# A change to a kernel

A Trainium2 kernel in raw Bass. Each change is traced through the code before it is run; then its result is given, and at the end why.

## The inputs

From the reference program:

~~~python
D_MODEL = 1024
BATCH = 1
SEQ = 128
DEPTH = 2
DEC_BATCH = 1
DEC_SEQ = 256
PAST_LEN = 128
F32 = jnp.float32
GRID_W = 64
BLOCK = 128
ROPE_BASE = 10000.0
NEG = -1e30
LN_EPS = 1e-5
RMS_EPS = 1e-6
HY_W = 256
HY_BANDS = 16
HY_EMB = 1 + 2 * HY_BANDS
HY_FFN = 64
HY_SIN_FREQ = 1.0
HY_FAST_DECAY = 0.3
HY_SLOW_DECAY = 1.5
HY_TARGET = 1e-2
WIN_HEADS = 4
WIN_KV_HEADS = 2
WIN_HD = 64
WINDOW = 128
RET_HEADS = 4
RET_DK = 64
RET_DV = 128
MLA_HEADS = 4
MLA_Q_LORA = 256
MLA_KV_LORA = 128
MLA_NOPE = 64
MLA_ROPE = 32
MLA_V = 64
N_EXPERTS = 16
N_GROUPS = 4
TOP_K = 2
D_EXPERT = 256
ROUTE_SCALE = 2.5
N_BRANCH = 4
ALPHA = (2.0 * DEPTH) ** 0.25
BETA = (8.0 * DEPTH) ** -0.25
COL_SIZES = (3 * HY_W,
             WIN_HEADS * WIN_HD, WIN_KV_HEADS * WIN_HD, WIN_KV_HEADS * WIN_HD,
             RET_HEADS * RET_DK, RET_HEADS * RET_DK, RET_HEADS * RET_DV, RET_HEADS * RET_DV,
             MLA_Q_LORA, MLA_KV_LORA, MLA_ROPE,
             N_BRANCH * D_MODEL)
~~~

The reference program's inputs, by name, type and shape:

~~~text
x_prompt: float32 [1, 128, 1024]
x_sample: float32 [1, 256, 1024]
cache_win_k: float32 [1, 2, 128, 2, 64]
cache_win_v: float32 [1, 2, 128, 2, 64]
cache_mla_ckv: float32 [1, 2, 128, 128]
cache_mla_krope: float32 [1, 2, 128, 32]
state_ret_fwd: float32 [1, 2, 4, 64, 128]
state_ret_bwd: float32 [1, 2, 4, 64, 128]
c: float32 [1, 1024]
c_ctx: float32 [1024]
w_ada: float32 [2, 1024, 6144]
b_ada: float32 [2, 6144]
w_in: float32 [2, 1024, 7328]
hy_conv_w: float32 [2, 3, 768]
hy_conv_b: float32 [2, 768]
hy_w1: float32 [2, 33, 64]
hy_b1: float32 [2, 64]
hy_w2: float32 [2, 64, 64]
hy_b2: float32 [2, 64]
hy_w3: float32 [2, 64, 1024]
hy_bias: float32 [2, 2, 256]
win_sink: float32 [2, 4]
ret_decay_fwd: float32 [2, 4]
ret_decay_bwd: float32 [2, 4]
mla_q_norm: float32 [2, 256]
mla_kv_norm: float32 [2, 128]
mla_w_uq: float32 [2, 256, 384]
mla_w_ukv: float32 [2, 128, 512]
w_br_a: float32 [2, 256, 1024]
w_br_b: float32 [2, 256, 1024]
w_br_c: float32 [2, 512, 1024]
w_br_d: float32 [2, 256, 1024]
w_out: float32 [2, 1024, 1024]
ln1_g: float32 [2, 1024]
ln1_b: float32 [2, 1024]
ln2_g: float32 [2, 1024]
ln2_b: float32 [2, 1024]
router_w: float32 [1024, 16]
router_b: float32 [16]
moe_w_gate: float32 [2, 16, 1024, 256]
moe_w_up: float32 [2, 16, 1024, 256]
moe_w_down: float32 [2, 16, 256, 1024]
~~~

## The kernel

This version passes the check below. Parts that the changes do not touch are left out, as marked.

~~~python
import math
from contextlib import ExitStack
import numpy as np
import concourse.bass as bass
from concourse import mybir
F32 = mybir.dt.float32
F32R = mybir.dt.float32r
BF16 = mybir.dt.bfloat16
ALU = mybir.AluOpType
ACT = mybir.ActivationFunctionType
AX = mybir.AxisListType
P = 128
D = 1024
DT = D // P
DEPTH = 2
LP, LS = 128, 256
TOK = LP + LS
NT = TOK // P
GRID_W = 64
SEG = ((0, LP), (LP, TOK))
HYC = 256
BANDS, HY_FFN = 16, 64
HY_EMB = 1 + 2 * BANDS
HEADS = 4
WIN_HD = 64
NOPE, ROPE, MV = 64, 32, 64
QK = NOPE + ROPE
DV = 128
N_EXPERTS, N_GROUPS, D_EXPERT = 16, 4, 256
EPG = N_EXPERTS // N_GROUPS
ROUTE_SCALE = 2.5
ALPHA = (2.0 * DEPTH) ** 0.25
LN_EPS, RMS_EPS = 1e-5, 1e-6
NEG = -1e30
TWO_PI_A = 6.28125
TWO_PI_B = 2.0 * math.pi - TWO_PI_A
ROUND = 1.5 * 2.0 ** 23
PI_BELOW = 3.1415925
SLOTS = 6
MIX_SLOTS = 4
SPLIT_SLOTS = 3
OUT_HELD = 4
BANKS = 8
ADA_UNITS = 4
ADA_BLOCKS = 6 * D // (ADA_UNITS * P)
ADA_FIRST = 2 * D // (ADA_UNITS * P)
FT = 3
GROUP = 32
GROUPS = P // GROUP
def reader(unit):
    if unit.startswith("ada"):
        n = int(unit[3:])
        return f"a{n // ADA_UNITS}" if n % ADA_UNITS == ADA_UNITS - 1 else None
    if unit.startswith("out"):
        return f"out{NT - 1}1" if unit == f"out{DT - 1}" else None
    if unit.startswith("br"):
        return unit[:3] + "3"
    if unit[:2] in ("rv", "rg", "cq", "ck"):
        n = int(unit[2])
        return None if n % 2 == 0 else unit[:2] + (str(n // 2) if unit[0] == "r" else "") + str(NT - 1)
    if unit == "krope":
        return "krp"
    if unit[0] == "g" and unit[1:].isdigit():
        return "gate" + unit[1:]
    return unit
def gate(d, b):
    return (f"gate{d}{b}", [f"g{d}{b}"], [f"gate{d}{b}"])
def ada(n):
    return (f"a{n}", [f"ada{ADA_UNITS * n + i}" for i in range(ADA_UNITS)], [f"a{n}"])
def mod(n):
    return (f"m{n}", [], [f"m{n}"])
def stages():
    s = [ada(0), ada(1), ada(2), ada(3), mod(0), mod(1), mod(2), mod(3),
         ("hT", [], [f"hT{d}" for d in range(DT)]),
         ("fil1", [], ["fil1"]),
         ("hy", [f"hy{i}" for i in range(6)], [f"hy{i}" for i in range(6)]),
         ("fil2", [], ["fil2"]),
         ("rk", ["rk0", "rk1"], ["rk0", "rk1"]),
         ("rq", ["rq0", "rq1"], ["rq0", "rq1"]),
         ("fil3", [], [f"fil3{t}{o}" for t in range(FT) for o in range(2)]),
         ("vT", [], [f"vT{t}" for t in range(NT)]),
         ("rv0", ["rv0", "rv1"], [f"rv0{t}" for t in range(NT)]),
# ... lines 83 to 87 left out
         ("rg1", ["rg2", "rg3"], [f"rg1{t}" for t in range(NT)]),
         ("uT", [], [f"uT{t}" for t in range(NT)]),
         ("wq", ["wq0", "wq1"], ["wq0", "wq1"]),
         ("wk", ["wk"], ["wk"]),
         ("U1", [], [f"U1{f}" for f in range(FT)])]
    for h in range(HEADS):
        s += [(f"ra{h}", [], [f"ra{h}a", f"ra{h}b"])]
        s += [gate(0, h)]
        s += [(f"ro{h}", [], [f"ro{h}"])]
    s += [("yu", [], ["yu0", "yu1"]),
          ("kr", [], ["kr"]),
          ("qkrot", [], ["pq", "pk"]),
          ("kBo", [], ["kBo"]),
          ada(4),
          ("cq", ["cq0", "cq1"], [f"cq{t}" for t in range(NT)]),
          mod(4),
          ("ck", ["ck0", "ck1"], [f"ck{t}" for t in range(NT)]),
          ("krp", ["krope"], ["krp"]),
          ("rs", [], ["rsf", "rsb"])]
    for t in range(NT):
        s += [(f"sB{t}", [], [f"sB{t}{h}" for h in range(HEADS)])]
        if t == 1:
            s += [("dT", [], ["cqT0", "cqT1", "ckT", "krO"])]
        s += [[gate(1, 0)], [gate(1, 1), gate(1, 2)], [gate(1, 3), gate(2, 0)]][t] + [ada(5 + t)]
        s += [(f"pB{t}", [], [f"pB{t}{h}" for h in range(HEADS)]), mod(5 + t), (f"oB{t}", [], [f"oB{t}"])]
    s += [("qD", [], [f"qD{h}" for h in range(HEADS)]),
          ("rK", [], ["rK"]),
          ("kD", [], [f"kD{h}" for h in range(HEADS)]),
          ("vD", [], ["vD0", "vD1"]),
          ("rD", [], ["rD0", "rD1"]),
          ada(8), mod(8)]
    for t in range(NT):
        s += [(f"sD{t}", [], [f"sD{t}{h}" for h in range(HEADS)])]
        s += [[gate(2, 1), gate(2, 2)], [gate(2, 3), gate(3, 0)], [gate(3, 1), gate(3, 2)]][t] + [ada(9 + t)]
        s += [(f"pD{t}", [], [f"pD{t}{h}" for h in range(HEADS)]), mod(9 + t), (f"oD{t}", [], [f"oD{t}"])]
    s += [gate(3, 3),
          ("ycT", [], [f"ycT{k}" for k in range(4)]),
          ]
    for d in range(DT):
        if d >= 4:
            s += [gate(d, b) for b in range(4)]
        s += [(f"br{d}", [f"br{d}a", f"br{d}b"], [f"br{d}{b}" for b in range(4)])]
    s += [("g1", [], [f"g1{c}{h}" for c in range(2) for h in range(2)]),
          ("out", [f"out{k}" for k in range(DT)], [f"out{t}{h}" for t in range(NT) for h in range(2)]),
          ("g2", [], [f"g2{c}{h}" for c in range(2) for h in range(2)]),
          ("h2T", [], [f"h2T{d}" for d in range(DT)]),
          ("rt", [], ["rt"]),
# ... lines 135 to 137 left out
UNITS = [u for _, us, _ in stages() for u in us]
JOBS = [j for _, _, js in stages() for j in js]
UNIT_AT = {u: i for i, u in enumerate(UNITS)}
UNITS_BEFORE = [len(UNITS[s::MIX_SLOTS]) if s < MIX_SLOTS else 0 for s in range(SLOTS)]
UNITS_LAYER = [n + N_EXPERTS for n in UNITS_BEFORE]
MOE_SLOT = [(MIX_SLOTS + j) % SLOTS for j in range(SLOTS)]
IN_UNITS = ([f"hy{i}" for i in range(6)] + ["rk0", "rk1", "rq0", "rq1"] + [f"rv{i}" for i in range(4)]
            + [f"rg{i}" for i in range(4)] + ["wq0", "wq1", "wk", "cq0", "cq1", "ck0", "ck1", "krope"]
            + [f"g{d}{b}" for d in range(DT) for b in range(4)])
SPLIT_UNITS = [u for u in UNITS if u in IN_UNITS]
HALF_UNITS = [u for u in SPLIT_UNITS if reader(u) is None]
ITEMS = [i for n, us, _ in stages() if us for i in ([n] if n[0] == "a" else us)]
SPLIT_AHEAD = {ITEMS[i - 1]: u for i, u in enumerate(ITEMS) if u in SPLIT_UNITS and i and u != SPLIT_UNITS[0]}
SUM_JOBS = [f"sum{t}{h}" for t in range(NT) for h in range(2)]
JOB_AT = {j: i for i, j in enumerate(JOBS)}
JOBS_BEFORE = [len(JOBS[b::BANKS]) for b in range(BANKS)]
assert JOB_AT["cbT"] % BANKS > 1
GATE_BANK, UP_BANK, SUM_BANK = 0, 1, 2
JOBS_LAYER = [n + (2 * N_EXPERTS if b < SUM_BANK else 1) for b, n in enumerate(JOBS_BEFORE)]
JOB_AT |= {j: BANKS * JOBS_BEFORE[SUM_BANK + n] + SUM_BANK + n for n, j in enumerate(SUM_JOBS)}
PARTS = [("conv_w", 18), ("conv_b", 6), ("hy_bias", 4), ("hy_b1", 1), ("hy_b2", 1), ("hy_w1", HY_FFN),
         ("hy_w2", HY_FFN), ("decay", 12), ("q_norm", 2), ("b_ada", 48), ("sink", HEADS), ("kv_norm", 128),
         ("s0f", 2 * DV), ("s0b", 2 * DV), ("ctx_k", LP), ("ctx_v", 2 * WIN_HD), ("ctx_ckv", LP), ("ctx_kr", LP),
         ("w_uq", 2 * HEADS * QK), ("w_ukv", HEADS * (NOPE + MV))]
PART_AT = {}
_at = 0
for _n, _w in PARTS:
    PART_AT[_n] = (_at, _w)
    _at += _w
N_PARAM = _at
CONSTS = [("fwd_s", 2 * 2 * LS), ("fwd_p", 2 * LP), ("inv_s", 2 * 2 * LS), ("inv_p", 2 * LP), ("zT", TOK),
# ... lines 169 to 171 left out
CONST_AT = {}
_at = 0
for _n, _w in CONSTS:
    CONST_AT[_n] = (_at, _w)
    _at += _w
N_CONST = _at
def shape_constants():
    c = {}
    def dft(L):
        w = np.pi * (np.arange(L) + 0.5) / L
        a = np.arange(L)[:, None] * w[None, :]
        return np.cos(a), np.sin(a)
    def by_tile(a):
        return a.reshape(-1, P, a.shape[1]).transpose(1, 0, 2)
# ... lines 186 to 205 left out
    def swap(n, half):
        m = np.zeros((n, n))
        for i in range(n):
            j = i + half if (i // half) % 2 == 0 else i - half
            m[j, i] = 1.0
        return m
    def rope(rot):
        nf = rot // 4
        inv = np.float32(10000.0) ** (-np.arange(nf, dtype=np.float32) / nf)
        row = np.repeat(np.arange(LS // GRID_W, dtype=np.float32), GRID_W)
        col = np.tile(np.arange(GRID_W, dtype=np.float32), LS // GRID_W)
        ang = np.concatenate([row[:, None] * inv, col[:, None] * inv], -1)
        co, si = np.cos(ang).T, np.sin(ang).T
        return np.concatenate([co, co], 0), np.concatenate([-si, si], 0)
# ... lines 220 to 224 left out
    c["cos_b"], c["sin_b"] = np.tile(cb, (2, 1)), np.tile(sb, (2, 1))
# ... lines 226 to 237 left out
    for n, w in (("row_sel", 2), ("expert_sel", N_EXPERTS)):
        c[n] = np.tile(np.eye(GROUP)[:, :w], (GROUPS, 1))
    block = np.concatenate([np.asarray(c[n], np.float32).reshape(P, w) for n, w in CONSTS], 1)
# ... lines 241 to 243 left out
def build(nc, x_in, cond, units_ada, units_in, units_br, units_out, units_moe, params, hy_w3, ln_rows, router_w,
          router_b, consts, dist, hy_decay, y_prompt, y_sample, new_k, new_v, new_ckv, new_krope, new_rf, new_rb):
    x_dram = nc.dram_tensor("x_of_layer", [P, NT, D], F32, kind="Internal").ap()
    comb_dram = nc.dram_tensor("combine_rows", [N_EXPERTS, TOK], F32, kind="Internal").ap()
    with ExitStack() as ctx:
        def sb(name, shape):
            return ctx.enter_context(nc.sbuf_tensor(name, shape, F32))
        def raw_sem(name):
            return ctx.enter_context(nc.semaphore(name))
        psum = ctx.enter_context(nc.psum_tensor("psum", [P, BANKS, 512], F32))
# ... lines 254 to 256 left out
        X = sb("X", [P, NT, D])
        hT_at = nc.sbuf_base
        sb("hT", [P, DT, TOK])
# ... lines 260 to 267 left out
        R1 = sb("R1", [P, 10752])
        GR = sb("GR", [P, 6144])
        RE = sb("RE", [P, 3328])
# ... lines 271 to 293 left out
        def split(name, *shape):
            t = nc.alloc_sbuf_tensor_at(name, [P, *shape], F32R, offset=split_at[0])
            split_at[0] += 4 * int(np.prod(shape))
            assert split_at[0] <= mixers_end
            return t
# ... lines 299 to 307 left out
        def region(t, at, *shape):
            n = int(np.prod(shape))
            v = t[:, at:at + n]
            if len(shape) == 2:
                return v.rearrange("p (a b) -> p a b", a=shape[0])
            if len(shape) == 3:
                return v.rearrange("p (a b c) -> p a b c", a=shape[0], b=shape[1])
            return v
        def part(name):
            a, w = PART_AT[name]
            return prm[:, a:a + w]
        def const(name):
            a, w = CONST_AT[name]
            return cst[:, a:a + w]
        Kc, Ks = region(R1, 0, FT, 512), region(R1, 1536, FT, 512)
        zc = region(R1, 3072, 6, TOK)
        U = region(R1, 5376, FT, 2, HYC)
# ... lines 325 to 334 left out
        qD = region(R1, 2784, HEADS, TOK)
        kD = region(R1, 4320, HEADS, 512)
# ... lines 337 to 351 left out
        E = region(RE, 0, HEADS, 4, P)
        AT = region(RE, 2048, 2, 640)
        dst = region(RE, 2048, 6, P)
        S = region(RE, 0, HEADS, TOK)
        PT = region(RE, 1536, HEADS, TOK)
# ... lines 357 to 360 left out
        ycT = rv[:, :, :].rearrange("p a b -> p (a b)")[:, 0:4 * TOK].rearrange("p (a b) -> p a b", a=4)
        ident = const("ident")
        uq = part("w_uq").rearrange("p (a b) -> p a b", a=2)
        ukv = part("w_ukv").rearrange("p (a b) -> p a b", a=HEADS)
        comb = region(R1, 7680, NT, N_EXPERTS)
        combT = region(R1, 7680 + 64, TOK)
        scores = region(R1, 7680 + 512, NT * N_GROUPS, EPG)
        kout = region(R1, 9216, P)
        fc = region(RE, TOK, TOK)
        sqj = region(RE, 2048, 256)
        upd = region(RE, 0, 2, 512)
        mod_rows = ([region(R1, 512 * n, 512) for n in range(ADA_FIRST)]
                    + [region(R1, 9472 + 512 * (n % 2), 512) for n in range(ADA_FIRST, ADA_BLOCKS)])
        rows = region(R1, 7680 + 1024, 640)
        rt_rows = region(R1, 9472, TOK)
        comb_rows = comb_dram.rearrange("(a b) (c n) -> a b c n", b=2, c=1)
        slot_loaded = [raw_sem(f"slot_loaded{s}") for s in range(SLOTS)]
        layer_free = raw_sem("layer_free")
        filled = [raw_sem(f"bank_filled{b}") for b in range(BANKS)]
        drained = [raw_sem(f"bank_drained{b}") for b in range(BANKS)]
        zeros = ctx.enter_context(nc.sbuf_tensor("zeros", [P, 512], BF16))
        per_layer = {}
        def sem(name, increments):
            s = raw_sem(name)
            per_layer[name] = increments
            return s
        def nth(l, s, k):
            return l * per_layer[s.name] + k
# ... lines 389 to 465 left out
        def settle(eng):
            eng.sem_inc(settled, 1)
        def bank(job):
            return JOB_AT[job] % BANKS
        def filling(l, job):
            return l * JOBS_LAYER[bank(job)] + JOB_AT[job] // BANKS + 2
        def draining(l, job):
            return l * JOBS_LAYER[bank(job)] + JOB_AT[job] // BANKS + 1
        def slot_of(unit):
            return UNIT_AT[unit] % MIX_SLOTS
        def loading(l, unit):
            s = slot_of(unit)
            return l * (16 * UNITS_LAYER[s]) + 16 * (UNIT_AT[unit] // MIX_SLOTS + 1)
        def wait_read(eng, l, u):
            if (job := reader(u)) is not None:
                eng.wait_ge(filled[bank(job)], filling(l, job))
                psum[:, bank(job), :]
            elif u.startswith("ada"):
                n = int(u[3:])
                eng.wait_ge(ada_used, nth(l, ada_used, (ADA_UNITS - 1) * (n // ADA_UNITS) + n % ADA_UNITS + 1))
            elif u in HALF_UNITS:
                eng.wait_ge(half_used, nth(l, half_used, HALF_UNITS.index(u) + 1))
            else:
                eng.wait_ge(out_used, nth(l, out_used, int(u[3:]) + 1))
        block = ctx.enter_context(nc.Block())
        @block.sync
        def _(sp):
# ... lines 493 to 497 left out
            def source(l, u):
                if u.startswith("ada"):
                    return units_ada[l, int(u[3:])]
                if u.startswith("br"):
                    return units_br[l, 2 * int(u[2]) + "ab".index(u[3])]
                if u.startswith("out"):
                    return units_out[l, int(u[3:])]
                return units_in[l, IN_UNITS.index(u)]
            def slot(s):
                return ring[:, s, :, :].rearrange("p a b -> p (a b)")
            with sp.Fori(0, DEPTH) as l:
                for i, u in enumerate(UNITS):
                    s = i % MIX_SLOTS
                    if i >= MIX_SLOTS:
                        wait_read(sp, l, UNITS[i - MIX_SLOTS])
                    else:
                        sp.wait_ge(w_lo_ready, nth(l, w_lo_ready, MOE_SLOT.index(s) + 1))
                    src = source(l, u)
                    sp.dma_start(slot(s)[:, 0:src.shape[1]], src).then_inc(slot_loaded[s], 16)
# ... lines 517 to 534 left out
        def _(pe):
# ... lines 536 to 581 left out
            def turn_rows(job, parts):
                pe.wait_ge(drained[bank(job)], draining(l, job))
                o = psum[:, bank(job), :]
                at = 0
                for a in parts:
                    n, m = a.shape[0], a.shape[1]
                    i = nc.tensor.transpose(o[0:m, at:at + n], a, ident[0:n, 0:n])
                    at += n
                i.then_inc(filled[bank(job)], 1)
            def do_gate(d, b):
                project(f"g{d}{b}", f"gate{d}{b}")
# ... lines 593 to 633 left out
            def modulation_columns(n):
                pe.wait_ge(mod_rows_ready, nth(l, mod_rows_ready, n + 1))
                pe.wait_ge(drained[bank(f"m{n}")], draining(l, f"m{n}"))
                o = psum[:, bank(f"m{n}"), :]
                for j in range(ADA_UNITS):
                    i = mm(o[:, 2 * j:2 * j + 2], mod_rows[n][:, j * P:(j + 1) * P], const("row_sel"),
                           start=True, stop=True)
                i.then_inc(filled[bank(f"m{n}")], 1)
            def rows_of(job, col, ready):
                pe.wait_ge(mod_ready, nth(l, mod_ready, ready))
                for c in range(2):
                    for h in range(2):
                        pe.wait_ge(drained[bank(f"{job}{c}{h}")], draining(l, f"{job}{c}{h}"))
                        o = psum[:, bank(f"{job}{c}{h}"), :]
                        for d in range(4):
                            i = mm(o[:, d * P:(d + 1) * P],
                                   modT[:, col + 4 * h + d, c:c + 1].to_broadcast([P, P]), ident, start=True, stop=True)
                        i.then_inc(filled[bank(f"{job}{c}{h}")], 1)
# ... lines 652 to 668 left out
            def attend_turn(n, t):
                pe.wait_ge(prob_ready, nth(l, prob_ready, (0 if n == "B" else 3) + t + 1))
                for h in range(HEADS):
                    turn_rows(f"p{n}{t}{h}", [S[:, h, c * P:(c + 1) * P] for c in range(1 if t == 0 else 3)])
# ... lines 673 to 692 left out
            for name, us, js in stages():
# ... lines 694 to 777 left out
                elif name.startswith("ro"):
# ... lines 779 to 784 left out
                    A = AT[:, h % 2, :]
# ... lines 786 to 827 left out
                elif name == "qD":
                    pe.wait_ge(dT_ready, nth(l, dT_ready, 3))
                    for h in range(HEADS):
                        pe.wait_ge(drained[bank(f"qD{h}")], draining(l, f"qD{h}"))
                        o = psum[:, bank(f"qD{h}"), :]
                        for k in range(2):
                            i = mm(o[0:QK, 0:TOK], uq[:, k, h * QK:(h + 1) * QK], cqT[:, k, :],
                                   start=k == 0, stop=k == 1)
                        i.then_inc(filled[bank(f"qD{h}")], 1)
                elif name == "rK":
                    pe.wait_ge(krr_ready, nth(l, krr_ready, 1))
# ... lines 839 to 843 left out
                elif name == "kD":
                    for h in range(HEADS):
                        pe.wait_ge(drained[bank(f"kD{h}")], draining(l, f"kD{h}"))
                        o = psum[:, bank(f"kD{h}"), :]
                        w = ukv[:, h, 0:NOPE]
                        mm(o[0:NOPE, 0:TOK], w, ckvT, start=True, stop=True)
                        mm(o[0:NOPE, TOK:512], w, part("ctx_ckv"), start=True, stop=True).then_inc(filled[bank(f"kD{h}")], 1)
                elif name == "vD":
                    for x in range(2):
# ... lines 853 to 859 left out
                elif name == "rD":
                    pe.wait_ge(qD_ready, nth(l, qD_ready, 4))
                    for x in range(2):
                        pe.wait_ge(drained[bank(f"rD{x}")], draining(l, f"rD{x}"))
                        o = psum[:, bank(f"rD{x}"), :]
                        settle(pe)
                        for y in range(2):
                            i = mm(o[NOPE:QK, y * LS:(y + 1) * LS], const("perm_d")[NOPE:QK, :],
                                   qD[NOPE:QK, 2 * x + y, LP:TOK], start=True, stop=True)
                        i.then_inc(filled[bank(f"rD{x}")], 1)
                elif name[:2] in ("sB", "sD"):
                    n, t = name[1], int(name[2])
# ... lines 872 to 903 left out
                    for b, n in enumerate((2, 2, 4, 2)):
                        pe.wait_ge(drained[bank(f"br{d}{b}")], draining(l, f"br{d}{b}"))
                        o = psum[:, bank(f"br{d}{b}"), :]
                        for k in range(n):
                            w = (wa if at < 5 else wb)[:, at % 5, :]
                            i = mm(o[:, 0:TOK], w, src[at], start=k == 0, stop=k == n - 1)
                            at += 1
                        i.then_inc(filled[bank(f"br{d}{b}")], 1)
                elif name == "g1":
                    rows_of("g1", 16, 6)
                elif name == "g2":
                    rows_of("g2", 40, ADA_BLOCKS)
                elif name == "out":
                    pe.wait_ge(merged_ready, nth(l, merged_ready, 8))
                    for j in js:
                        pe.wait_ge(drained[bank(j)], draining(l, j))
                        psum[:, bank(j), :]
                    def out_product(k, t):
                        w = ring[:, slot_of(f"out{k}"), :, :].rearrange("p a b -> p (a b)")
                        for h in range(2):
                            i = mm(psum[:, bank(js[2 * t + h]), :], merged[:, k, t * P:(t + 1) * P],
                                   w[:, h * 512:(h + 1) * 512], start=k == 0, stop=k == DT - 1,
                                   skip_group_check=True)
                            if k == DT - 1:
                                i.then_inc(filled[bank(js[2 * t + h])], 1)
                        if k < DT - 1 and t == NT - 1:
                            i.then_inc(out_used, 1)
# ... lines 931 to 977 left out
            def down_tile(f, t):
                hi, lo = w_hi[:, (4 + f) % SPLIT_SLOTS, :], w_lo[:, (4 + f) % SPLIT_SLOTS, :]
                a_hi, a_lo = hid_hi[:, f, t * P:(t + 1) * P], hid_lo[:, f, t * P:(t + 1) * P]
                for h in range(2):
                    o, c = psum[:, SUM_BANK + 2 * t + h, :], slice(h * 512, (h + 1) * 512)
                    mm(o, a_hi, hi[:, c], start=False, stop=False, skip_group_check=True)
                    mm(o, a_hi, lo[:, c], start=False, stop=False, skip_group_check=True)
                    i = mm(o, a_lo, hi[:, c], start=False, stop=False, skip_group_check=True)
                return i
            def down(e, f):
                pe.wait_ge(w_lo_ready, l * (6 * N_EXPERTS) + e * 6 + SLOTS + 4 + f + 1)
                pe.wait_ge(hid_ready, l * 32 + e * 2 + f + 1)
                for t in range(NT):
                    i = down_tile(f, t)
                i.then_inc(down_used, 1)
            def close_tile(t):
                for b in (SUM_BANK + 2 * t, SUM_BANK + 2 * t + 1):
                    mm(psum[:, b, :], zeros[:, 0:P], zeros[:, :], start=False, stop=True,
                       skip_group_check=True).then_inc(filled[b], 1)
# ... lines 997 to 1028 left out
        def _(pool):
# ... lines 1030 to 1033 left out
            def product_s(order):
                pool.wait_ge(U_ready, nth(l, U_ready, 3 * order + 3))
                pool.wait_ge(K_ready, nth(l, K_ready, 6))
                if order == 1:
                    pool.wait_ge(filled[bank("yv1")], filling(l, "yv1"))
                    psum[:, bank("yv1"), :]
                o = slice(order * HYC, (order + 1) * HYC)
                nc.gpsimd.tensor_tensor(Ys, U[:, :, 0, :], Ks[:, :, o], ALU.mult)
                nc.gpsimd.tensor_tensor(hyB, U[:, :, 1, :], Kc[:, :, o], ALU.mult)
                pool.drain()
                nc.gpsimd.tensor_tensor(Ys, Ys, hyB, ALU.add).then_inc(Ys_ready, 1)
# ... lines 1045 to 1050 left out
            for name, us, js in stages():
# ... lines 1052 to 1070 left out
                elif name == "dT":
# ... lines 1072 to 1076 left out
                    pool.dma_start(new_krope[l], dtok[:, 0, 384:416]).then_inc(outs_stored, 16)
            wait_read(pool, l, SPLIT_UNITS[-1])
            pool.wait_ge(x_stored, nth(l, x_stored, 16))
            settle(pool)
# ... lines 1081 to 1098 left out
        def _(act):
            F = nc.scalar.activation
# ... lines 1101 to 1105 left out
            def rsqrt(a, b, value):
                act.wait_ge(var_ready, value)
                F(rstd[:, a:b], mv[:, a:b, 1], ACT.Ln)
                act.drain()
                return F(rstd[:, a:b], rstd[:, a:b], ACT.Exp, scale=-0.5)
            def next_var():
                var_turn[0] += 1
                return nth(l, var_ready, var_turn[0])
            def plain_norm(xn, t, value):
                rsqrt(NT + t, NT + t + 1, value)
                act.drain()
                F(nmean[:, t, 1:2], nmean[:, t, 0:1], ACT.Identity, scale=rstd[:, NT + t:NT + t + 1])
                act.drain()
                F(xn[:, t, :], X[:, t, :], ACT.Identity, scale=rstd[:, NT + t:NT + t + 1], bias=nmean[:, t, 1:2])
            def norms(xn):
                rsqrt(0, 1, next_var()).then_inc(rstd_ready, 1)
                rsqrt(1, 2, next_var()).then_inc(rstd_ready, 1)
                plain_norm(xn, 0, next_var())
                rsqrt(2, 3, next_var()).then_inc(rstd_ready, 1)
                plain_norm(xn, 1, next_var())
                plain_norm(xn, 2, next_var())
                act.drain().then_inc(xn_ready, 1)
            def take_gate(d, b):
                if d >= 4:
                    act.wait_ge(merged_ready, nth(l, merged_ready, d - 3))
                act.wait_ge(filled[bank(f"gate{d}{b}")], filling(l, f"gate{d}{b}"))
                F(gates[:, 4 * (d % 4) + b, :], psum[:, bank(f"gate{d}{b}"), 0:TOK], ACT.Sigmoid).then_inc(drained[bank(f"gate{d}{b}")], 1)
                act.drain().then_inc(gate_ready, 1)
            def high_part(e, j, layer_first=False):
                s = MOE_SLOT[j]
                act.wait_ge(slot_loaded[s], l * (16 * UNITS_LAYER[s]) + e * 16 + 16 * (UNITS_BEFORE[s] + 1))
                if layer_first:
                    pass
                elif j in (1, 2):
                    act.wait_ge(down_used, l * 32 + e * 2 + j)
                else:
                    b, n = {0: (UP_BANK, 0), 3: (GATE_BANK, 1), 4: (UP_BANK, 1), 5: (GATE_BANK, 2)}[j]
                    act.wait_ge(filled[b], l * JOBS_LAYER[b] + e * 2 + JOBS_BEFORE[b] + n + 1)
                F(w_hi[:, j % SPLIT_SLOTS, :], ring[:, s, :, :].rearrange("p a b -> p (a b)"), ACT.Copy)
                act.drain().then_inc(w_hi_ready, 1)
            def silu_gate(e, f):
                b = GATE_BANK
                act.wait_ge(filled[b], l * JOBS_LAYER[b] + e * 2 + JOBS_BEFORE[b] + f + 2)
                F(sg[:, f, :], psum[:, b, 0:TOK], ACT.Silu).then_inc(drained[b], 1)
                act.drain().then_inc(silu_ready, 1)
# ... lines 1151 to 1153 left out
            l = layer.enter_context(act.Fori(0, DEPTH))
            def high_of_unit(u):
                n = SPLIT_UNITS.index(u)
                act.wait_ge(slot_loaded[slot_of(u)], loading(l, u))
                if n >= 2:
                    wait_read(act, l, SPLIT_UNITS[n - 2])
                F(u_hi[:, n % 2, :], ring[:, slot_of(u), :, :].rearrange("p a b -> p (a b)"), ACT.Copy)
                act.drain().then_inc(u_hi_ready, 1)
            for name, us, js in stages():
                if name == "hT":
                    high_of_unit(SPLIT_UNITS[0])
                for item in [name] if name[0] == "a" else us:
                    if item in SPLIT_AHEAD:
                        high_of_unit(SPLIT_AHEAD[item])
                if name[0] == "a":
                    n = int(name[1:])
                    if n in (ADA_FIRST, ADA_FIRST + 1):
                        act.wait_ge(Yc_ready, nth(l, Yc_ready, 2))
                        act.wait_ge(Ys_ready, nth(l, Ys_ready, 2))
                    elif n > ADA_FIRST:
                        act.wait_ge(filled[bank(f"m{n - 2}")], filling(l, f"m{n - 2}"))
                        psum[:, bank(f"m{n - 2}"), :]
                    act.wait_ge(filled[bank(name)], filling(l, name))
                    F(mod_rows[n], psum[:, bank(name), :], ACT.Copy).then_inc(drained[bank(name)], 1)
                    act.drain().then_inc(mod_rows_ready, 1)
                elif name in ("hT", "h2T"):
                    act.wait_ge(mod_ready, nth(l, mod_ready, ADA_FIRST if name == "hT" else ADA_BLOCKS))
                    s, sc = (0, 8) if name == "hT" else (24, 32)
                    for d in range(1, DT, 2):
                        act.wait_ge(filled[bank(js[d])], filling(l, js[d]))
                        o = psum[:, bank(js[d]), :]
                        h = h32 if name == "hT" else h2
                        for c, (a, b) in enumerate(SEG):
# ... lines 1187 to 1189 left out
                        act.drain().then_inc(hT_odd, 1)
                        act.wait_ge(hT_even, nth(l, hT_even, (0 if name == "hT" else 4) + d // 2 + 1))
                        for dd in (d - 1, d):
                            F(x_hi[:, dd, :], h[:, dd, :], ACT.Copy)
# ... lines 1194 to 1199 left out
                elif name == "K":
                    for j in js:
                        f = int(j[2])
                        act.wait_ge(x_split, nth(l, x_split, DT))
                        act.wait_ge(filled[bank(j)], filling(l, j))
                        F((Kc if j[1] == "c" else Ks)[:, f, :], psum[:, bank(j), :], ACT.Copy).then_inc(drained[bank(j)], 1)
                        act.drain().then_inc(K_ready, 1)
                elif name == "vT":
# ... lines 1208 to 1223 left out
                elif name == "rk":
                    for j in range(2):
                        act.wait_ge(filled[bank(f"rk{j}")], filling(l, f"rk{j}"))
                        F(rk[:, j, :], psum[:, bank(f"rk{j}"), 0:TOK], ACT.Copy, scale=64.0 ** -0.5).then_inc(drained[bank(f"rk{j}")], 1)
                        act.drain().then_inc(rk_ready, 1)
                elif name == "rq":
                    for j in range(2):
                        act.wait_ge(filled[bank(f"rq{j}")], filling(l, f"rq{j}"))
                        F(rq[:, j, :], psum[:, bank(f"rq{j}"), 0:TOK], ACT.Copy).then_inc(drained[bank(f"rq{j}")], 1)
                        act.drain().then_inc(rq_ready, 1)
                elif name in ("rv0", "rv1"):
# ... lines 1235 to 1237 left out
                    for t in range(NT):
                        act.wait_ge(filled[bank(f"{name}{t}")], filling(l, f"{name}{t}"))
                        F(rv[:, t, c:c + 256], psum[:, bank(f"{name}{t}"), 0:256], ACT.Copy).then_inc(drained[bank(f"{name}{t}")], 1)
                        act.drain().then_inc(rv_ready, 1)
                elif name in ("rg0", "rg1"):
# ... lines 1243 to 1247 left out
                elif name in ("U0", "U1"):
                    for f in range(FT):
# ... lines 1250 to 1252 left out
                        act.wait_ge(filled[bank(f"{name}{f}")], filling(l, f"{name}{f}"))
                        F(U[:, f, :, :].rearrange("p a b -> p (a b)"), psum[:, bank(f"{name}{f}"), :], ACT.Copy).then_inc(drained[bank(f"{name}{f}")], 1)
                        act.drain().then_inc(U_ready, 1)
                elif name == "wq":
                    for j in range(2):
                        act.wait_ge(filled[bank(f"wq{j}")], filling(l, f"wq{j}"))
                        F(qB[:, j, :], psum[:, bank(f"wq{j}"), 0:TOK], ACT.Copy).then_inc(drained[bank(f"wq{j}")], 1)
                        act.drain().then_inc(qB_raw, 1)
                elif name == "wk":
                    act.wait_ge(filled[bank("wk")], filling(l, "wk"))
                    F(kB[:], psum[:, bank("wk"), 0:TOK], ACT.Copy).then_inc(drained[bank("wk")], 1)
                    act.drain().then_inc(kB_raw, 1)
                elif name.startswith("gate"):
# ... lines 1266 to 1268 left out
                elif name == "rs":
                    for x in range(2):
                        act.wait_ge(filled[bank(js[x])], filling(l, js[x]))
                        F(st_out[:, x, :], psum[:, bank(js[x]), :][0:64, :], ACT.Copy).then_inc(drained[bank(js[x])], 1)
                        act.drain().then_inc(st_ready, 1)
                    act.wait_ge(dtok_raw, nth(l, dtok_raw, 3))
# ... lines 1275 to 1294 left out
                elif name[:2] in ("pB", "pD"):
                    n = P if name[2] == "0" else TOK
                    for h in (1, 3):
                        act.wait_ge(filled[bank(js[h])], filling(l, js[h]))
                        F(PT[:, h, 0:n], psum[:, bank(js[h]), :][:, 0:n], ACT.Copy).then_inc(drained[bank(js[h])], 1)
                        act.drain().then_inc(PT_ready, 1)
                elif name == "dT":
# ... lines 1302 to 1305 left out
                    act.wait_ge(filled[bank("ckT")], filling(l, "ckT"))
                    F(ckvT, psum[:, bank("ckT"), 0:TOK], ACT.Copy).then_inc(drained[bank("ckT")], 1)
                    act.drain().then_inc(dT_ready, 1)
                elif name == "qD":
                    for h in range(HEADS):
                        act.wait_ge(filled[bank(js[h])], filling(l, js[h]))
                        F(qD[0:QK, h, :], psum[:, bank(js[h]), :][0:QK, 0:TOK], ACT.Copy).then_inc(drained[bank(js[h])], 1)
                        act.drain().then_inc(qD_ready, 1)
                elif name == "kD":
                    for h in range(HEADS):
                        act.wait_ge(filled[bank(js[h])], filling(l, js[h]))
                        F(kD[0:NOPE, h, :], psum[:, bank(js[h]), :][0:NOPE, :], ACT.Copy).then_inc(drained[bank(js[h])], 1)
                        act.drain().then_inc(kD_nope, 1)
                elif name == "vD":
# ... lines 1320 to 1372 left out
        def _(dve):
            V = nc.vector
# ... lines 1375 to 1377 left out
            def variance(t, row):
                for h in range(2):
                    V.bn_stats(stats[:, t, h, :], X[:, t, h * 512:(h + 1) * 512])
                dve.drain()
                V.bn_aggr(mv[:, row, :], stats[:, t, :, :].rearrange("p a b -> p (a b)"))
                dve.drain()
                V.tensor_scalar(mv[:, row, 1:2], mv[:, row, 1:2], LN_EPS, None, ALU.add)
                if row >= NT:
                    V.tensor_scalar(nmean[:, t, 0:1], mv[:, row, 0:1], -1.0, None, ALU.mult)
                dve.drain().then_inc(var_ready, 1)
# ... lines 1388 to 1402 left out
            def product_c(order):
                dve.wait_ge(U_ready, nth(l, U_ready, 3 * order + 3))
                dve.wait_ge(K_ready, nth(l, K_ready, 6))
                o = slice(order * HYC, (order + 1) * HYC)
                V.tensor_tensor(Yc, U[:, :, 0, :], Kc[:, :, o], ALU.mult)
                V.tensor_tensor(hyA, U[:, :, 1, :], Ks[:, :, o], ALU.mult)
                dve.drain()
                V.tensor_tensor(Yc, Yc, hyA, ALU.subtract)
                dve.drain().then_inc(Yc_ready, 1)
            def scaled_sum(js, gbc, t):
                for h in range(2):
                    c = slice(h * 512, h * 512 + 512)
                    j = js[2 * t + h]
                    dve.wait_ge(filled[bank(j)], filling(l, j))
                    V.tensor_tensor(upd[:, h, :], psum[:, bank(j), :], gbc[:, min(t, 1), c],
                                    ALU.mult).then_inc(drained[bank(j)], 1)
                dve.drain()
                V.scalar_tensor_tensor(out=X[:, t, :], in0=X[:, t, :], scalar=ALPHA,
                                       in1=upd.rearrange("p a b -> p (a b)"), op0=ALU.mult, op1=ALU.add)
                dve.drain()
            def norm_rows(t, g_row):
                rs_turn[0] += 1
                dve.wait_ge(rstd_ready, nth(l, rstd_ready, rs_turn[0]))
                V.scalar_tensor_tensor(out=X[:, t, :], in0=X[:, t, :], scalar=mv[:, t, 0:1], in1=lnr[:, g_row, :],
                                       op0=ALU.subtract, op1=ALU.mult)
                dve.drain()
                V.scalar_tensor_tensor(out=X[:, t, :], in0=X[:, t, :], scalar=rstd[:, t:t + 1],
                                       in1=lnr[:, g_row + 1, :], op0=ALU.mult, op1=ALU.add)
                dve.drain()
# ... lines 1432 to 1444 left out
            def low_part(it, i, j):
                dve.wait_ge(w_hi_ready, l * (6 * N_EXPERTS) + it * 12 + 6 * i + j + 1)
                V.tensor_tensor(w_lo[:, j % SPLIT_SLOTS, :], ring[:, MOE_SLOT[j], :, :].rearrange("p a b -> p (a b)"),
                                w_hi[:, j % SPLIT_SLOTS, :].bitcast(F32), ALU.subtract)
                dve.drain().then_inc(w_lo_ready, 1)
# ... lines 1450 to 1464 left out
            def second_expert(it):
                for j in range(4):
                    low_part(it, 1, j)
                hidden(it, 1, 0)
                low_part(it, 1, 4)
                low_part(it, 1, 5)
                hidden(it, 1, 1)
# ... lines 1472 to 1475 left out
            def low_of_input(name, d):
                dve.wait_ge(x_hi_ready, nth(l, x_hi_ready, (0 if name == "hT" else DT) + d + 1))
                if name == "hT":
                    if d == 0:
                        dve.wait_ge(x_stored, nth(l, x_stored, 16))
                    V.tensor_tensor(x_lo[:, d, :], h32[:, d, :], x_hi[:, d, :].bitcast(F32), ALU.subtract)
                    dve.drain().then_inc(x_split, 1)
                else:
                    V.tensor_tensor(h_lo[:, d, :], h2[:, d, :], h_hi[:, d, :].bitcast(F32), ALU.subtract)
                    dve.drain().then_inc(h_split, 1)
            def low_of_unit(u):
                n = SPLIT_UNITS.index(u)
                dve.wait_ge(u_hi_ready, nth(l, u_hi_ready, n + 1))
                V.tensor_tensor(ring_lo[:, slot_of(u), :], ring[:, slot_of(u), :, :].rearrange("p a b -> p (a b)"),
                                u_hi[:, n % 2, :].bitcast(F32), ALU.subtract)
                dve.drain().then_inc(u_lo_ready, 1)
            for name, us, js in stages():
                if name == "hT":
                    low_of_unit(SPLIT_UNITS[0])
                for item in [name] if name[0] == "a" else us:
                    if name != "hy" and item in SPLIT_AHEAD:
                        low_of_unit(SPLIT_AHEAD[item])
                if name[0] == "m":
                    n = int(name[1:])
                    at = ADA_UNITS * n
                    m = modT[:, at:at + ADA_UNITS, :]
                    bias = part("b_ada")[:, at:at + ADA_UNITS].rearrange("p (a b) -> p a b", b=1).to_broadcast(
                        [P, ADA_UNITS, 2])
                    o = psum[:, bank(name), 0:2 * ADA_UNITS].rearrange("p (a b) -> p a b", b=2)
                    dve.wait_ge(filled[bank(name)], filling(l, name))
                    if at // DT in (1, 4):
# ... lines 1507 to 1537 left out
                        V.tensor_tensor(ftmp, psum[:, bank(j), :], hydec[:, t, :], ALU.mult).then_inc(drained[bank(j)], 1)
                        dve.drain()
                        c = slice(o * HYC, (o + 1) * HYC)
                        V.tensor_tensor(hs[:, t, c], ftmp[:, 0:HYC], ftmp[:, HYC:512], ALU.add)
                        V.tensor_tensor(hd[:, t, c], ftmp[:, 0:HYC], ftmp[:, HYC:512], ALU.subtract)
                        dve.drain().then_inc(taps_ready, 1)
                elif name == "hy":
                    cw = part("conv_w").rearrange("p (a b) -> p a b", a=6)
                    for n in range(6):
                        low_of_unit(SPLIT_AHEAD[us[n]])
                        dve.wait_ge(filled[bank(js[n])], filling(l, js[n]))
                        o = psum[:, bank(js[n]), :]
                        z = zc[:, n, :]
                        V.tensor_scalar(z, o[:, 0:TOK], cw[:, n, 1:2], part("conv_b")[:, n:n + 1], ALU.mult, ALU.add)
                        dve.drain()
                        for a, b in SEG:
                            V.scalar_tensor_tensor(out=z[:, a + 1:b], in0=o[:, a:b - 1], scalar=cw[:, n, 0:1],
                                                   in1=z[:, a + 1:b], op0=ALU.mult, op1=ALU.add)
                        dve.drain()
# ... lines 1557 to 1594 left out
                elif name.startswith("ra"):
# ... lines 1596 to 1606 left out
                    A = AT[:, h % 2, :]
# ... lines 1608 to 1670 left out
                elif name in ("cq", "ck"):
                    for t in range(NT):
                        dve.wait_ge(filled[bank(f"{name}{t}")], filling(l, f"{name}{t}"))
                        o = psum[:, bank(f"{name}{t}"), :]
                        if name == "cq":
                            V.tensor_copy(dtok[:, t, 0:256], o[:, 0:256]).then_inc(drained[bank(f"cq{t}")], 1)
                        else:
                            V.tensor_copy(vB[:, t, :], o[:, 0:P])
                            V.tensor_copy(dtok[:, t, 256:384], o[:, P:256]).then_inc(drained[bank(f"ck{t}")], 1)
                            dve.drain().then_inc(dtok_raw, 1)
                            dve.sem_inc(vB_ready, 1)
# ... lines 1682 to 1739 left out
                    V.tensor_copy(krr, psum[:, bank("krp"), 0:TOK]).then_inc(drained[bank("krp")], 1)
# ... lines 1741 to 1794 left out
                elif name == "rl":
                    dve.wait_ge(scores_ready, nth(l, scores_ready, 1))
                    G = NT * N_GROUPS
# ... lines 1798 to 1803 left out
                    def ranks(v, n, rank, big, ties):
# ... lines 1805 to 1807 left out
                        B = big.rearrange("p (g e a) -> p g e a", e=EPG, a=EPG)
                        T = ties.rearrange("p (g e a) -> p g e a", e=EPG, a=EPG)
# ... lines 1810 to 1870 left out
def kernel(**inputs):
# ... lines 1872 to 1874 left out
    def k_tiles(w):
        n = w.shape[2] // P
        return np.ascontiguousarray(w.reshape(w.shape[0], DT, P, n, P).transpose(0, 3, 2, 1, 4)).reshape(
            w.shape[0], n, P, DT * P)
    def k_halves(w):
        n = w.shape[2] // 256
        return w.reshape(w.shape[0], 2, DT // 2, P, n, 256).transpose(0, 4, 1, 3, 2, 5).reshape(
            w.shape[0], 2 * n, P, DT * P)
    w_in = a["w_in"]
    at = np.cumsum([0, 768, 256, 128, 128, 256, 256, 512, 512, 256, 128, 32, 4096])
    hy, wq, wk, wv, rq, rk, rv, rg, cq, ck, kr, g = (w_in[:, :, at[i]:at[i + 1]] for i in range(12))
# ... lines 1886 to 1914 left out
    def rows(x, n=P, at=0):
        out = np.zeros((DEPTH, P, int(np.prod(x.shape[2:]))), np.float32)
        out[:, at:at + x.shape[1]] = x.reshape(x.shape[0], x.shape[1], -1)
        return out
    def wide(x):
        return np.broadcast_to(x[:, None], (DEPTH, P) + x.shape[1:])
    def pairs(x):
        return np.stack([np.repeat(x[:, [2 * j, 2 * j + 1]], 64, 1) for j in range(2)], 2)
    def state(x):
        return x[0].reshape(DEPTH, 2, 2, 64, DV).transpose(0, 2, 3, 1, 4).reshape(DEPTH, P, 2, DV)
# ... lines 1925 to 1943 left out
    blocks = []
# ... lines 1945 to 1954 left out
    args = {n: nc.dram_tensor(n, v.shape, mybir.dt.from_np(v.dtype), kind="ExternalInput").ap()
# ... lines 1956 to 1959 left out
    for n, shape in outs.items():
        args[n] = nc.dram_tensor(n, shape, F32, kind="ExternalOutput").ap()
# ... lines 1962 to 1968 left out
~~~

## The check

Each version is built for the chip and then run in the instruction-level simulator with its race detector on. The run must end, and the outputs must be finite and agree with the reference within bounds. A version can fail by a data race, a semaphore race, a deadlock, NaN or inf, wrong values, a read of memory that it has not written, or a refusal by the build. The simulator fills memory that was never written with NaN and refuses most reads of bytes that still belong to an earlier tile.

## Change 1, to the kernel above

~~~diff
--- before.py
+++ after.py
@@ -41,7 +41,7 @@
 SPLIT_SLOTS = 3
 OUT_HELD = 4
 BANKS = 8
-ADA_UNITS = 4
+ADA_UNITS = 2
 ADA_BLOCKS = 6 * D // (ADA_UNITS * P)
 ADA_FIRST = 2 * D // (ADA_UNITS * P)
 FT = 3
@@ -70,7 +70,7 @@
 def mod(n):
     return (f"m{n}", [], [f"m{n}"])
 def stages():
-    s = [ada(0), ada(1), ada(2), ada(3), mod(0), mod(1), mod(2), mod(3),
+    s = [ada(n) for n in range(ADA_FIRST)] + [mod(n) for n in range(ADA_FIRST)] + [
          ("hT", [], [f"hT{d}" for d in range(DT)]),
          ("fil1", [], ["fil1"]),
          ("hy", [f"hy{i}" for i in range(6)], [f"hy{i}" for i in range(6)]),
@@ -94,35 +94,37 @@
         s += [(f"ra{h}", [], [f"ra{h}a", f"ra{h}b"])]
         s += [gate(0, h)]
         s += [(f"ro{h}", [], [f"ro{h}"])]
+    blocks = iter(range(ADA_FIRST, ADA_BLOCKS))
+    def block():
+        n = next(blocks)
+        return [ada(n)] + ([mod(n - 1)] if n > ADA_FIRST else [])
     s += [("yu", [], ["yu0", "yu1"]),
           ("kr", [], ["kr"]),
           ("qkrot", [], ["pq", "pk"]),
           ("kBo", [], ["kBo"]),
-          ada(4),
-          ("cq", ["cq0", "cq1"], [f"cq{t}" for t in range(NT)]),
-          mod(4),
-          ("ck", ["ck0", "ck1"], [f"ck{t}" for t in range(NT)]),
-          ("krp", ["krope"], ["krp"]),
+          ("cq", ["cq0", "cq1"], [f"cq{t}" for t in range(NT)]), *block(),
+          ("ck", ["ck0", "ck1"], [f"ck{t}" for t in range(NT)]), *block(),
+          ("krp", ["krope"], ["krp"]), *block(),
           ("rs", [], ["rsf", "rsb"])]
     for t in range(NT):
         s += [(f"sB{t}", [], [f"sB{t}{h}" for h in range(HEADS)])]
         if t == 1:
             s += [("dT", [], ["cqT0", "cqT1", "ckT", "krO"])]
-        s += [[gate(1, 0)], [gate(1, 1), gate(1, 2)], [gate(1, 3), gate(2, 0)]][t] + [ada(5 + t)]
-        s += [(f"pB{t}", [], [f"pB{t}{h}" for h in range(HEADS)]), mod(5 + t), (f"oB{t}", [], [f"oB{t}"])]
-    s += [("qD", [], [f"qD{h}" for h in range(HEADS)]),
+        for d, b in ([(1, 0)], [(1, 1), (1, 2)], [(1, 3), (2, 0)])[t]:
+            s += [gate(d, b), *block()]
+        s += [(f"pB{t}", [], [f"pB{t}{h}" for h in range(HEADS)]), (f"oB{t}", [], [f"oB{t}"])]
+    s += [("qD", [], [f"qD{h}" for h in range(HEADS)]), *block(),
           ("rK", [], ["rK"]),
-          ("kD", [], [f"kD{h}" for h in range(HEADS)]),
+          ("kD", [], [f"kD{h}" for h in range(HEADS)]), *block(),
           ("vD", [], ["vD0", "vD1"]),
-          ("rD", [], ["rD0", "rD1"]),
-          ada(8), mod(8)]
+          ("rD", [], ["rD0", "rD1"]), *block()]
     for t in range(NT):
         s += [(f"sD{t}", [], [f"sD{t}{h}" for h in range(HEADS)])]
-        s += [[gate(2, 1), gate(2, 2)], [gate(2, 3), gate(3, 0)], [gate(3, 1), gate(3, 2)]][t] + [ada(9 + t)]
-        s += [(f"pD{t}", [], [f"pD{t}{h}" for h in range(HEADS)]), mod(9 + t), (f"oD{t}", [], [f"oD{t}"])]
-    s += [gate(3, 3),
-          ("ycT", [], [f"ycT{k}" for k in range(4)]),
-          ]
+        for d, b in ([(2, 1), (2, 2)], [(2, 3), (3, 0)], [(3, 1), (3, 2)])[t]:
+            s += [gate(d, b)] + (block() if (d, b) != (3, 2) else [])
+        s += [(f"pD{t}", [], [f"pD{t}{h}" for h in range(HEADS)]), (f"oD{t}", [], [f"oD{t}"])]
+    s += [mod(ADA_BLOCKS - 1), gate(3, 3),
+          ("ycT", [], [f"ycT{k}" for k in range(4)])]
     for d in range(DT):
         if d >= 4:
             s += [gate(d, b) for b in range(4)]
@@ -146,8 +148,16 @@
             + [f"g{d}{b}" for d in range(DT) for b in range(4)])
 SPLIT_UNITS = [u for u in UNITS if u in IN_UNITS]
 HALF_UNITS = [u for u in SPLIT_UNITS if reader(u) is None]
-ITEMS = [i for n, us, _ in stages() if us for i in ([n] if n[0] == "a" else us)]
-SPLIT_AHEAD = {ITEMS[i - 1]: u for i, u in enumerate(ITEMS) if u in SPLIT_UNITS and i and u != SPLIT_UNITS[0]}
+SPLIT_AT = {}
+_next, _used = 0, 0
+for _n, _us, _ in stages()[[n for n, _, _ in stages()].index("hT"):]:
+    if _n[0] not in "ampo" or _n in ("out",):
+        SPLIT_AT[_n] = SPLIT_UNITS[_next:_used + 2]
+        _next = max(_next, min(_used + 2, len(SPLIT_UNITS)))
+        if _us and _us[0] in SPLIT_UNITS:
+            _used += len(_us)
+            SPLIT_AT[_n] = SPLIT_AT[_n] + SPLIT_UNITS[_next:_used + 1]
+            _next = max(_next, min(_used + 1, len(SPLIT_UNITS)))
 SUM_JOBS = [f"sum{t}{h}" for t in range(NT) for h in range(2)]
 JOB_AT = {j: i for i, j in enumerate(JOBS)}
 JOBS_BEFORE = [len(JOBS[b::BANKS]) for b in range(BANKS)]
@@ -369,8 +379,8 @@
         fc = region(RE, TOK, TOK)
         sqj = region(RE, 2048, 256)
         upd = region(RE, 0, 2, 512)
-        mod_rows = ([region(R1, 512 * n, 512) for n in range(ADA_FIRST)]
-                    + [region(R1, 9472 + 512 * (n % 2), 512) for n in range(ADA_FIRST, ADA_BLOCKS)])
+        mod_rows = ([region(R1, ADA_UNITS * P * n, ADA_UNITS * P) for n in range(ADA_FIRST)]
+                    + [region(R1, 9472 + ADA_UNITS * P * (n % 2), ADA_UNITS * P) for n in range(ADA_FIRST, ADA_BLOCKS)])
         rows = region(R1, 7680 + 1024, 640)
         rt_rows = region(R1, 9472, TOK)
         comb_rows = comb_dram.rearrange("(a b) (c n) -> a b c n", b=2, c=1)
@@ -910,7 +920,7 @@
                             at += 1
                         i.then_inc(filled[bank(f"br{d}{b}")], 1)
                 elif name == "g1":
-                    rows_of("g1", 16, 6)
+                    rows_of("g1", 16, 3 * DT // ADA_UNITS)
                 elif name == "g2":
                     rows_of("g2", 40, ADA_BLOCKS)
                 elif name == "out":
@@ -1160,11 +1170,8 @@
                 F(u_hi[:, n % 2, :], ring[:, slot_of(u), :, :].rearrange("p a b -> p (a b)"), ACT.Copy)
                 act.drain().then_inc(u_hi_ready, 1)
             for name, us, js in stages():
-                if name == "hT":
-                    high_of_unit(SPLIT_UNITS[0])
-                for item in [name] if name[0] == "a" else us:
-                    if item in SPLIT_AHEAD:
-                        high_of_unit(SPLIT_AHEAD[item])
+                for u in SPLIT_AT.get(name, []):
+                    high_of_unit(u)
                 if name[0] == "a":
                     n = int(name[1:])
                     if n in (ADA_FIRST, ADA_FIRST + 1):
@@ -1174,7 +1181,7 @@
                         act.wait_ge(filled[bank(f"m{n - 2}")], filling(l, f"m{n - 2}"))
                         psum[:, bank(f"m{n - 2}"), :]
                     act.wait_ge(filled[bank(name)], filling(l, name))
-                    F(mod_rows[n], psum[:, bank(name), :], ACT.Copy).then_inc(drained[bank(name)], 1)
+                    F(mod_rows[n], psum[:, bank(name), 0:ADA_UNITS * P], ACT.Copy).then_inc(drained[bank(name)], 1)
                     act.drain().then_inc(mod_rows_ready, 1)
                 elif name in ("hT", "h2T"):
                     act.wait_ge(mod_ready, nth(l, mod_ready, ADA_FIRST if name == "hT" else ADA_BLOCKS))
@@ -1490,11 +1497,9 @@
                                 u_hi[:, n % 2, :].bitcast(F32), ALU.subtract)
                 dve.drain().then_inc(u_lo_ready, 1)
             for name, us, js in stages():
-                if name == "hT":
-                    low_of_unit(SPLIT_UNITS[0])
-                for item in [name] if name[0] == "a" else us:
-                    if name != "hy" and item in SPLIT_AHEAD:
-                        low_of_unit(SPLIT_AHEAD[item])
+                if name != "hy":
+                    for u in SPLIT_AT.get(name, []):
+                        low_of_unit(u)
                 if name[0] == "m":
                     n = int(name[1:])
                     at = ADA_UNITS * n
@@ -1544,7 +1549,8 @@
                 elif name == "hy":
                     cw = part("conv_w").rearrange("p (a b) -> p a b", a=6)
                     for n in range(6):
-                        low_of_unit(SPLIT_AHEAD[us[n]])
+                        if n < len(SPLIT_AT["hy"]):
+                            low_of_unit(SPLIT_AT["hy"][n])
                         dve.wait_ge(filled[bank(js[n])], filling(l, js[n]))
                         o = psum[:, bank(js[n]), :]
                         z = zc[:, n, :]
~~~

### Trace

1. The hunks, in order.
 - `ADA_UNITS` goes from 4 to 2, so `ADA_BLOCKS` goes from 12 to 24 and `ADA_FIRST` from 4 to 8. This touches `a{n}`/`m{n}` jobs, `reader`, `wait_read`, `ada_used`, `mod_rows_ready` and `mod_ready`.
 - `stages()`: the first blocks are listed by comprehension. The later ones are drawn by `block()`, which gives `ada(n)` and `mod(n - 1)` after `cq`, `ck`, `krp`, most gates of the B and D loops, `qD`, `kD` and `rD`. Unit order, job order, slots and banks move.
 - `SPLIT_AHEAD` is replaced by `SPLIT_AT`, a table of which units ACT and DVE split at which stage (`u_hi`, `ring_lo`, `u_hi_ready`, `u_lo_ready`).
 - `mod_rows`: 256-column regions of `R1`.
 - `rows_of("g1", ...)`: the threshold becomes `3 * DT // ADA_UNITS`.
 - ACT: the split loop uses `SPLIT_AT`; the `mod_rows` copy takes 256 columns.
 - DVE: the split loop uses `SPLIT_AT`; in `hy` the split is guarded by a length.

2. Does `block()` run out or leave blocks over? Blocks 8 to 23 are 16. The calls are 3 (`cq`, `ck`, `krp`), 1 + 2 + 2 in the B loop, 3 (`qD`, `kD`, `rD`), then 2 + 2 + 1 in the D loop, where (3,2) is skipped: 16. Mods 8 to 22 come from `block()`, and `mod(ADA_BLOCKS - 1)` adds 23. The count closes.

3. Banks: 12 more `a` jobs and 12 more `m` jobs are 24, a multiple of 8, so every job after `m23` keeps its bank, including `cbT` and the expert banks. `JOBS_BEFORE` grows by 3 per bank and is computed. There are still 48 ada units, so `UNITS_BEFORE` is unchanged.

4. `mod_rows`: the first 8 regions cover `R1` 0 to 2048, as 4 of 512 did. The later ones cover 9472 to 9984, inside the former 9472 to 10496. Reuse by parity is guarded by `act.wait_ge(filled[bank(f"m{n - 2}")], ...)`; at `a10` that is `m8`, already listed before `a10`. The first two wait for `Yc_ready` and `Ys_ready`. `g1` reads `modT` rows 16 to 23, which blocks 8 to 11 write, and 3·8/2 = 12 blocks are awaited. These close. The body of `modulation` and the declared increments of `ada_used` are left out.

5. `SPLIT_AT`, first trips. `hT`: `_used` = 0, so units 0 and 1 (`hy0`, `hy1`). `hy`: `_used` becomes 6 and the slice is units 2 to 6, five entries. On DVE the guard gives trips n = 0 to 4 one split each, and n = 5 none. Unit 2 waits on `filled` of `hy0`, whose low part was made at `hT`. `hy1` is unit 17 of `UNITS`, and its load waits for unit 13, `ada13`, read by `a6` before `hT`. No cycle here.

6. Middle trips need unit numbers. Before `cq0` there are 16 ada, 6 `hy`, 2 `rk`, 2 `rq`, 4 `rv`, 4 `rg`, 3 `wq`/`wk` and 4 gate units: 41. Then `cq0` 41, `cq1` 42, `ada16` 43, `ada17` 44, `ck0` 45, `ck1` 46, `ada18` 47, `ada19` 48, `krope` 49, `ada20` 50, `ada21` 51, `g10` 52, `ada22` 53, `ada23` 54, `g11` 55. In `SPLIT_UNITS`, `cq0` is 25, `krope` 29, `g10` 30 and `g11` 31.
 Can ACT wait there for a load that itself waits on later ACT work? Splitting unit u waits `slot_loaded` at `loading(l, u)`, and SP loads in order behind `wait_read(sp, l, UNITS[i - MIX_SLOTS])`. At `krp`, `_used` = 29, the slice ends at 31 and takes `g10`. Its load waits for unit 48, `ada19`, which `a9` reads, and ACT has passed `a9`. At `rs` it takes `g11`, whose load waits for unit 51, `ada21`, read by `a10`, also passed. Both close.

7. Further on: `g12` is unit 58, `g13` 61, `g20` 64.
 - `sB1`: `_used` = 31, takes split 32, `g12`; load waits for unit 54, `ada23`, read by `a11`, passed.
 - `gate12`: `_used` = 32, takes 33, `g13`; waits for unit 57, `ada25`, read by `a12`, passed.
 - `sB2`: `_used` = 33, takes 34, `g20`; waits for unit 60, `ada27`, read by `a13`, passed.
 - `gate13`: the slice is already exhausted, and `_used` becomes 34.

8. `gate20` next. On entry `_used` = 34, so `SPLIT_UNITS[_next:_used + 2]` is `[35:36]`, which is `g21`. What lies between `g20` and `g21` in `UNITS`? After `g20` (64) come `ada30`, `ada31` (65, 66), then with no split unit among them the blocks at `qD`, `kD` and `rD`: `ada32`, `ada33` (67, 68), `ada34`, `ada35` (69, 70), `ada36`, `ada37` (71, 72). `g21` is therefore unit 73, slot 1, and `loading` gives 16·(18 + 1) = 304 in the first layer.
 The load of unit 73 stands behind `wait_read` of unit 69, `ada34`. Its number is even, so `reader` gives None and SP waits `ada_used` at 1·17 + 0 + 1 = 18. That increment belongs to block 17, which PE reaches at stage `a17`, after `kD`.

9. Can PE reach `a17` while ACT sits in `gate20`? ACT runs `for u in SPLIT_AT.get(name, [])` first in each stage, so it stands at `act.wait_ge(slot_loaded[slot_of(u)], loading(l, u))` before its copy of `gate20` and before `a15`. PE's stage order after `gate20` is `a15`, `m14`, `pB2`, `oB2`, `qD`, `a16`, `m15`, `rK`, `kD`, `a17`.
 For `m15` PE runs `pe.wait_ge(mod_rows_ready, nth(l, mod_rows_ready, n + 1))`, that is 16. ACT has copied `a0` to `a14`, 15 increments; the sixteenth is made in `a15`, beyond its stall. So PE cannot pass `m15`. Independently, heads 1 and 3 of `PT` for `pB2` are copied by ACT, also beyond the stall. The waits form a ring: ACT waits for the load of `g21`, SP for `ada34` to be read, PE for ACT's `a15`.

10. Could some other increment release one of them? `slot_loaded[1]` is raised only by loads into slot 1. Unit 69 brings it to 16·18 = 288 and 304 needs unit 73 itself, so the threshold admits no substitute. `ada_used` at 18 likewise needs the eighteenth block. Timing plays no part, because SP and PE issue these stages in fixed order.

11. Remaining places. DVE meets `low_of_unit("g21")` at the same stage and stalls on `u_hi_ready`, joining the stop without causing it. The later slices for the D loop return to one ada pair between split units, as in step 7. `ring_lo` reuse stays covered by the slot load behind `slot_loaded`.

12. Weighing. The block counts, banks, `mod_rows` regions and `g1` threshold close. The split schedule counts ahead in split units alone, while three ada pairs without a gate now lie between `g20` and `g21`, more than the four-slot ring holds. The cycle of step 9 is certain in the first layer on every schedule, and nothing earlier in the printed lines fails. The forecast is a deadlock at `gate20`.

Verdict before the run: it deadlocks (chance of passing: 3 in 100).

### Result

The version deadlocked.

~~~text
DeadlockException: Deadlock detected!
simulate(): machine quiescent with 6 timeline(s) still parked — deadlock:
  Core 0: ACT waits for SP, SP waits for PE, PE waits for ACT.
  The program has branches, so an instruction said to be still to come may never run.
  Core 0: ACT is stuck at I-6217 (EventSemaphore, just before kernel.py:1170): slot_loaded1 (Sem101) is 288 and must be >= 304. SP I-88 (DMACopy, kernel.py:526) adds 16 on each pass of its loop, and SP is stuck in that loop at I-8973; 34 more instructions would add to it.
  Core 0: SP is stuck at I-8973 (FusedRegOps, just before kernel.py:526): ada_used (Sem123) is 16 and must be >= 17. PE I-1203 (Matmult, kernel.py:638) adds 1 on each pass of its loop, and PE is stuck in that loop at I-3340; 23 more instructions would add to it.
  Core 0: PE is stuck at I-3340 (EventSemaphore, just before kernel.py:696): PT_ready (Sem193) is 8 and must be >= 12. ACT I-6126 (Drain, just before kernel.py:1306) adds 1 on each pass of its loop, and ACT is stuck in that loop at I-6217; 23 more instructions would add to it.
  Core 0: DVE is stuck at I-7802 (TensorTensor, kernel.py:1496): u_hi_ready (Sem127) is 35 and must be >= 36. ACT I-5593 (Drain, just before kernel.py:1170) adds 1 on each pass of its loop, and ACT is stuck in that loop at I-6217; 57 more instructions would add to it.
  Core 0: PL is stuck at I-9075 (FusedRegOps, just before kernel.py:1091): bank_filled6 (Sem113) is 20 and must be >= 35. PE I-1361 (Matmult, kernel.py:638) adds 1 on each pass of its loop, and PE is stuck in that loop at I-3340; 37 more instructions would add to it.
~~~

## Trying a fix

Steps 8 and 9 found it: `slot_loaded1` at 288 of 304 is the load of `g21`. SP stops at `ada_used` 16 of 17 (`ada32`), PE at `PT_ready` 8 of 12. `SPLIT_AT` must bound lookahead by the ring, which also covers `g40` at `gate33`.

~~~diff
--- before.py
+++ after.py
@@ -149,14 +149,18 @@
 SPLIT_UNITS = [u for u in UNITS if u in IN_UNITS]
 HALF_UNITS = [u for u in SPLIT_UNITS if reader(u) is None]
+STAGE_OF = {u: k for k, (_, us, _) in enumerate(stages()) for u in us}
+def splits_within_ring(k, start, end):
+    return [u for u in SPLIT_UNITS[start:end] if STAGE_OF[UNITS[max(0, UNIT_AT[u] - MIX_SLOTS)]] <= k]
 SPLIT_AT = {}
 _next, _used = 0, 0
-for _n, _us, _ in stages()[[n for n, _, _ in stages()].index("hT"):]:
+for _k, (_n, _us, _) in enumerate(stages()):
     if _n[0] not in "ampo" or _n in ("out",):
-        SPLIT_AT[_n] = SPLIT_UNITS[_next:_used + 2]
-        _next = max(_next, min(_used + 2, len(SPLIT_UNITS)))
+        SPLIT_AT[_n] = splits_within_ring(_k, _next, _used + 2)
+        _next += len(SPLIT_AT[_n])
         if _us and _us[0] in SPLIT_UNITS:
             _used += len(_us)
-            SPLIT_AT[_n] = SPLIT_AT[_n] + SPLIT_UNITS[_next:_used + 1]
-            _next = max(_next, min(_used + 1, len(SPLIT_UNITS)))
+            _more = splits_within_ring(_k, _next, _used + 1)
+            SPLIT_AT[_n] = SPLIT_AT[_n] + _more
+            _next += len(_more)
 SUM_JOBS = [f"sum{t}{h}" for t in range(NT) for h in range(2)]
 JOB_AT = {j: i for i, j in enumerate(JOBS)}
~~~

A unit is now split only once the unit four places before it belongs to the current or an earlier stage. `g21` moves to `vD`, `g22` to `sD0`, and `g40` and `g41` to `br2`; the order and the entries before `gate20` stay. At `br2`, PE needs only banks drained by `br0`, so that wait closes. The remaining risk is the left-out increments of `ada_used`, `mod_ready` and `mod_rows_ready`, and the second layer, which has not yet run. Chance of passing: 77 in 100.

The patched version passed the check.

The run confirms the bound over both layers; the patched version was not run on a chip. It cures the fault by making the splits of `g21`, `g22`, `g40` and `g41` later, and it keeps the rest of the change. No run tested `g40` alone. "PE needs only banks drained by `br0`" is too strong: PE also needs the loads of `br2a` and `br2b`, and its stage starts in left-out lines, so that clause is partly a guess.

## Why change 1 failed

The load order in `wait_read(sp, l, UNITS[i - MIX_SLOTS])` decides it: a split may be awaited only once the unit four places back can be read without the waiting engine's later work. `SPLIT_AHEAD` had protected this by splitting a unit at the item just before it. A chip would hang too (not run): the Trainium skill's page on hangs lists unsatisfiable semaphore waits as a cause.

The trace in hindsight. Step 8 decided it, with `g21` at `gate20`; the message confirms its threshold.

Step 9 is false in its ring. "SP for `ada34` to be read": SP stood earlier, at the load of unit 71, which waits for `ada32`. "PE for ACT's `a15`": PE stopped on `PT_ready`, before `qD`, `a16` and `m15`. The step's own remark on `pB2` names the wait that held; the PE wait itself is in a left-out line, likely that of `oB2`.

Step 11 passes the later slices too easily. After `gate20`, `_used` is 35, so the slice at `qD` is `[36:37]` and takes `g22`, unit 76. Its load waits for unit 72, `ada37`, which `a18` reads only after `rD`. At `gate33` the slice takes `g40`, unit 98, whose load waits for `br2a`, read at `br2`. Both stops were hidden by the first, and the patched version moves both splits later.

The 16 blocks of step 2, the 41 units of step 6 and the slices of step 7 hold on recount. Step 4 left the increments of `ada_used` open; the value 16 after `a15` fits one increment per block, and the patched version's pass over both layers bears that out.

To carry over. When a look-ahead split or load schedule, or the order of units in a ring, is changed, check for each early wait that the unit as many places back as the ring has slots (four here), and each unit before it, can be read without any work that the waiting engine does after that wait, counting all units and not only those being split.
